# A change to a kernel

A Trainium2 kernel in Tile. Each change is traced through the code before it is run; then its result is given, and at the end why.

## The inputs

From the reference program:

~~~python
D_MODEL = 1024
BATCH = 1
SEQ = 256
DEPTH = 2
HEAD_DIM = 64
N_ATTN_HEADS = 8
N_KV_GROUPS = 2
GQA_RATIO = N_ATTN_HEADS // N_KV_GROUPS
ATTN_WIDTH = N_ATTN_HEADS * HEAD_DIM
N_MLP_GROUPS = 8
MLP_WIDTH = N_MLP_GROUPS * HEAD_DIM
MIX_WIDTH = ATTN_WIDTH + MLP_WIDTH
KV_WIDTH = N_KV_GROUPS * HEAD_DIM
N_BRANCH = 3
GATE_WIDTH = N_ATTN_HEADS * N_BRANCH
IN_SIZES = [ATTN_WIDTH] + [KV_WIDTH] * 6 + [GATE_WIDTH, MLP_WIDTH, MLP_WIDTH]
IN_WIDTH = ATTN_WIDTH + 6 * KV_WIDTH + GATE_WIDTH + 2 * MLP_WIDTH
ROT_DIM = HEAD_DIM // 4
ROPE_THETA = 500000.0
CMP_LEN = 32
CMP_STRIDE = 16
CMP_HIDDEN = 256
SEL_LEN = 64
N_SELECT = 16
WINDOW = 512
Q_BLOCK = 128
CHUNK = 128
D_FF = 2816
CONV_WIDTH = 3
PLE_DIM = 256
NORM_EPS = 1e-6
NEG = -1e30
FORCED = 1e9
kernel_name = "hybrid_nsa_gmlp_convffn_trunk"
_drawn_inputs = setup_inputs
def setup_inputs(seed: int = 0) -> dict:
    key = jax.random.key(seed)
    ks = jax.random.split(key, 32)
    L = DEPTH
    def nrm(k, shape, scale):
        return jax.random.normal(k, shape, dtype=jnp.float32) * scale
    def gain(k, shape):
        return 1.0 + nrm(k, shape, 0.05)
    return {
        "x": nrm(ks[0], (BATCH, SEQ, D_MODEL), 1.0),
        "p": nrm(ks[1], (DEPTH, BATCH, SEQ, PLE_DIM), 1.0),
        "pre_mix_g": gain(ks[2], (L, D_MODEL)),
        "w_in": nrm(ks[3], (L, D_MODEL, IN_WIDTH), D_MODEL ** -0.5),
        "cmp_pe": nrm(ks[4], (L, 2, CMP_LEN, HEAD_DIM), 0.1),
        "cmp_w1": nrm(ks[5], (L, 2, CMP_LEN * HEAD_DIM, CMP_HIDDEN), (CMP_LEN * HEAD_DIM) ** -0.5),
        "cmp_b1": nrm(ks[6], (L, 2, CMP_HIDDEN), 0.02),
        "cmp_w2": nrm(ks[7], (L, 2, CMP_HIDDEN, HEAD_DIM), CMP_HIDDEN ** -0.5),
        "cmp_b2": nrm(ks[8], (L, 2, HEAD_DIM), 0.02),
        "gmlp_ln_g": gain(ks[9], (L, MLP_WIDTH)),
        "gmlp_ln_b": nrm(ks[10], (L, MLP_WIDTH), 0.02),
        "gmlp_ws": nrm(ks[11], (L, N_MLP_GROUPS, CHUNK, CHUNK), 0.5 * CHUNK ** -0.5),
        "gmlp_bs": 1.0 + nrm(ks[12], (L, N_MLP_GROUPS, CHUNK), 0.1),
        "attn_out_g": gain(ks[13], (L, ATTN_WIDTH)),
        "mlp_out_g": gain(ks[14], (L, MLP_WIDTH)),
        "w_o": nrm(ks[15], (L, MIX_WIDTH, D_MODEL), MIX_WIDTH ** -0.5),
        "post_mix_g": gain(ks[16], (L, D_MODEL)),
        "pre_ffn_g": gain(ks[17], (L, D_MODEL)),
        "w_up": nrm(ks[18], (L, D_MODEL, 2 * D_FF), D_MODEL ** -0.5),
        "conv_w": nrm(ks[19], (L, CONV_WIDTH, 2 * D_FF), CONV_WIDTH ** -0.5),
        "conv_b": nrm(ks[20], (L, 2 * D_FF), 0.02),
        "w_down": nrm(ks[21], (L, D_FF, D_MODEL), D_FF ** -0.5),
        "post_ffn_g": gain(ks[22], (L, D_MODEL)),
        "ple_norm_g": gain(ks[23], (L, D_MODEL)),
        "w_ple_gate": nrm(ks[24], (L, D_MODEL, D_MODEL), D_MODEL ** -0.5),
        "w_ple_proj": nrm(ks[25], (L, PLE_DIM, D_MODEL), PLE_DIM ** -0.5),
    }
def setup_inputs(seed=0):
    import zlib
    import numpy as np
    out = dict(_drawn_inputs(seed))
    spreads = {}
    factors = {'cmp_b1': 3.416, 'gmlp_ln_g': 5.071, 'gmlp_ln_b': 23.874, 'ple_norm_g': 7.337}
    for name, (base, spread) in spreads.items():
        noise = np.random.default_rng([zlib.crc32(name.encode()), seed]).standard_normal(out[name].shape)
        drawn = base * np.exp(spread * noise) if base else spread * noise
        out[name] = __import__('jax').numpy.asarray(drawn.astype(out[name].dtype))
    for name, factor in factors.items():
        out[name] = (out[name] * factor).astype(out[name].dtype)
    return out
~~~

## The kernel

This version passes the check below. Parts that the changes do not touch are left out, as marked.

~~~python
from contextlib import ExitStack
import numpy as np
import concourse.bass as bass
import concourse.tile as tile
from concourse import mybir
from concourse._compat import with_exitstack
F32 = mybir.dt.float32
F32R = mybir.dt.float32r
BF = mybir.dt.bfloat16
AF = mybir.ActivationFunctionType
ALU = mybir.AluOpType
P = 128
L = 2
S = 256
D = 1024
# ... lines 16 to 21 left out
C_KV = list(range(512, 768)) + list(range(768, 896)) + list(range(1024, 1152))
C_Q = QCOLS
C_V = list(range(896, 1024)) + list(range(1152, 1280)) + [1280 + c for c in GCOLS]
C_U = list(range(1304, 1816))
C_G = list(range(1816, 2328))
PAR = {}
_o = 0
for _n, _w in (("bs", 8), ("pe", 32), ("b1", 4), ("conv_w", 132), ("conv_b", 44), ("w2", 256), ("b2", 128)):
    PAR[_n] = (_o, _w)
    _o += _w
# ... lines 32 to 34 left out
for _n, _w in (("pre_mix", 1024), ("ln_g", 512), ("ln_b", 512), ("mlp_out", 512), ("attn_out", 512),
               ("post_mix", 1024), ("pre_ffn", 1024), ("post_ffn", 1024), ("ple", 1024)):
    ROW[_n] = (_o, _w)
    _o += _w
NROW = _o
CST = {}
_o = 0
for _n, _w in (("cos", 32), ("sin", 32), ("ccos", 16), ("csin", 16), ("mask", 256), ("cmask", 32),
               ("cones", 32), ("blk", 8), ("fold", 128), ("ident", 128)):
    CST[_n] = (_o, _w)
# ... lines 45 to 54 stand in the diff
TAIL = 3
FFN = []
_d = 0
for _f in range(NF):
    FFN.append(("up", _f))
    if _f >= LAG and (_f - LAG) % 2 == 1 and _d < 11 - TAIL:
        FFN.append(("down", _d))
        _d += 1
FFN += [("down", i) for i in range(_d, 11)]
CHUNKS += [(k, 2048) for k in FFN]
CHUNKS += [(("gate", n, i), 2048) for n in range(2) for i in range(2)]
NCH = len(CHUNKS)
CIDX = {c[0]: i for i, c in enumerate(CHUNKS)}
COFF = []
_o = 0
for _l in range(L):
    for _k, _w in CHUNKS:
        COFF.append(_o)
        _o += P * _w
WTOT = _o
# ... lines 75 to 80 stand in the diff
    E = ctx.enter_context
    keep = E(tc.tile_pool(name="keep", bufs=1))
    rawp = E(tc.tile_pool(name="rawp", bufs=RAW_BUFS))
    hlp = E(tc.tile_pool(name="hlp", bufs=HL_BUFS))
    parp = E(tc.tile_pool(name="parp", bufs=2))
    mp = E(tc.tile_pool(name="mp", bufs=M_BUFS))
    x1p = E(tc.tile_pool(name="x1p", bufs=1))
    sm = E(tc.tile_pool(name="sm", bufs=16))
    psp = E(tc.tile_pool(name="psp", bufs=8, space=bass.MemoryType.PSUM))
    E(tc.manual_schedule())
    cnt = [0]
    def nm(s):
        cnt[0] += 1
        return f"{s}_{cnt[0]}"
    def m(cols=512, dt=F32):
        return mp.tile([P, cols], dt, tag="m", name=nm("m"))
    def ps():
        return psp.tile([P, 512], F32, tag="ps", name=nm("ps"))
    def small(c=1):
        return sm.tile([P, c], F32, tag=f"s{c}", name=nm("s"), bufs=16 if c < 8 else 6 if c < 48 else 2)
    raws, hls = {}, {}
    st = {"dma": 0, "split": 0, "part": 0, "old": 0, "tick": 0}
# ... lines 103 to 105 left out
    def emit_dma(parts=1):
# ... lines 107 to 109 left out
        w = CHUNKS[i % NCH][1]
        r = rawp.tile([P, 2048], F32, tag="raw", name=nm("raw"))
# ... lines 112 to 117 left out
    def split_high(parts=2):
        i = st["split"]
        w = CHUNKS[i % NCH][1]
        if st["part"] == 0:
            hls[i] = hlp.tile([P, 2, 2048], F32R, tag="hl", name=nm("hl"))
        j = st["part"]
        a, b = j * w // parts, (j + 1) * w // parts
        nc.scalar.activation(hls[i][:, 0, a:b], raws[i][:, a:b], AF.Copy)
        pend.append((i, a, b, j == parts - 1))
# ... lines 127 to 139 left out
    def tick(every=2):
        st["tick"] += 1
        if st["tick"] % every == 0:
            if pend:
                split_low()
            if can_split():
                split_high()
    def wget(l, key):
        i = l * NCH + CIDX[key]
        while st["split"] <= i:
            assert can_split(), (key, st)
            split_high()
        while pend and pend[0][0] <= i:
            split_low()
        return hls[i]
    def wdone(l, *keys):
        for key in keys:
            finished.add(l * NCH + CIDX[key])
        while st["old"] in finished:
            hls.pop(st["old"])
            st["old"] += 1
# ... lines 161 to 168 left out
    def load_row(l, name):
        o, w = ROW[name]
        g = [m() for _ in range(w // 512)]
        for i, v in enumerate(g):
            nc.sync.dma_start(v, rows[l, o + i * 512:o + (i + 1) * 512].partition_broadcast(P))
        return g
# ... lines 175 to 177 left out
    for _ in range(RAW_BUFS - 1):
        emit_dma()
    pt = load_par(0)
    def C(n):
        o, w = CST[n]
        return cs[:, o:o + w]
    ident = C("ident")
    nhalf = keep.tile([P, 1], F32, name="nhalf")
    nc.vector.memset(nhalf, -0.5)
    X0 = keep.tile([P, 2, 8, S], F32R, name="X0")
    kT = keep.tile([P, 2, 2, 528], F32R, name="kT")
    def load_ws(l):
        ws = [m(), m()]
        for i in range(2):
            nc.sync.dma_start(ws[i], wsT[l, :, i * 512:(i + 1) * 512])
            v = ws[i].rearrange("p (g t) -> p g t", g=4)
            nc.gpsimd.affine_select(v, v, pattern=[[0, 4], [1, P]], compare_op=ALU.is_ge, fill=0.0,
                                    base=0, channel_multiplier=-1)
        return ws
# ... lines 197 to 206 left out
        nc.gpsimd.tensor_tensor(r, v, nhalf, op=ALU.pow)
        return r
    def xpose(src, X, k0, t):
        b = ps()
        for c in range(4):
            nc.tensor.transpose(b[:, c * P:(c + 1) * P], src[:, c * P:(c + 1) * P], ident)
        bv = b.rearrange("p (k t) -> p k t", k=4)
        hi = X[:, 0, k0:k0 + 4, t * P:(t + 1) * P]
        nc.scalar.activation(hi, bv, AF.Copy)
        nc.vector.tensor_tensor(X[:, 1, k0:k0 + 4, t * P:(t + 1) * P], bv, hi.bitcast(F32), op=ALU.subtract)
    def mm3(o, X, k, t, w, start, stop):
        xh = X[:, 0, k, t * P:(t + 1) * P]
        xl = X[:, 1, k, t * P:(t + 1) * P]
        nc.tensor.matmul(o, xh, w[0], start=start, stop=False)
        nc.tensor.matmul(o, xh, w[1], start=False, stop=False)
        nc.tensor.matmul(o, xl, w[0], start=False, stop=stop)
    def norm_stat(t):
        ss = small(2)
# ... lines 225 to 227 left out
    def gained(t, g):
        y = [m(), m()]
        for n in range(2):
            nc.vector.tensor_tensor(y[n], h[:, t, n * 512:(n + 1) * 512], g[n], op=ALU.mult)
        return y
    def xpose2(y, X, t):
        for n in range(2):
            xpose(y[n], X, 4 * n, t)
    def post_update(t, banks, gb):
        ss = small(2)
        tmp = [m(), m()]
        for n in range(2):
            square_mean(banks[n], ss[:, n:n + 1])
            nc.vector.tensor_tensor(tmp[n], banks[n], gb[n], op=ALU.mult)
        r = rstd_of(ss, 2)
        for n in range(2):
            hv = h[:, t, n * 512:(n + 1) * 512]
            nc.vector.scalar_tensor_tensor(hv, tmp[n], r, hv, op0=ALU.mult, op1=ALU.add)
    def rope(v, n, cos, sin, p=P):
        ab = m()[:p, :n * 32].rearrange("p (s n d) -> p s n d", s=2, n=n)
        a, b = ab[:, 0], ab[:, 1]
        nc.vector.tensor_tensor(a, v[:, :, 0:16], cos.unsqueeze(1).to_broadcast([p, n, 16]), op=ALU.mult)
        nc.vector.tensor_tensor(b[:, :, 0:8], v[:, :, 8:16], sin[:, 0:8].unsqueeze(1).to_broadcast([p, n, 8]),
                                op=ALU.mult)
        nc.vector.tensor_tensor(b[:, :, 8:16], v[:, :, 0:8], sin[:, 8:16].unsqueeze(1).to_broadcast([p, n, 8]),
                                op=ALU.mult)
        nc.vector.tensor_tensor(v[:, :, 0:16], a, b, op=ALU.add)
    def trans(o, ap):
        k = ap.shape[0]
        nc.tensor.transpose(o, ap, ident[:k, :k])
    def G(n):
        o, w = PAR[n]
        return pt[:, o:o + w]
    xpose2(gained(0, g_in), X0, 0)
    rs = [norm_stat(0), None]
    y_in = gained(1, g_in)
    rs[1] = norm_stat(1)
# ... lines 265 to 285 stand in the diff
            v = d4(z)
            nc.scalar.activation(v[:, :, 0, :], o.rearrange("p (n d) -> p n d", n=8), AF.Copy, scale=rs[t])
            rope(v[:, n0:, 0, :], 8 - n0, C("cos")[:, t * 16:(t + 1) * 16], C("sin")[:, t * 16:(t + 1) * 16])
            nc.vector.tensor_copy(v[:, :, 1, :], v[:, :, 0, :])
        def k_trans(t, z):
            b = ps()
            for c in range(4):
                trans(b[:, c * P:(c + 1) * P], z[:, c * P:(c + 1) * P])
            b2 = ps()
            for gi in range(2):
                for i, br in enumerate((0, 1) if t == 0 else (1, 0)):
                    c = 4 + br * 2 + gi
                    trans(b2[:, (gi * 2 + i) * P:(gi * 2 + i + 1) * P], z[:, c * P:(c + 1) * P])
            bv = b.rearrange("p (c t) -> p c t", c=4)
            nc.scalar.activation(F[0:64, :, t * P:(t + 1) * P], bv[0:64], AF.Copy)
            if t == 0:
# ... lines 302 to 308 stand in the diff
            nc.vector.tensor_tensor(kT[:, 1, :, o0:o0 + 256], b2v, hi.bitcast(F32), op=ALU.subtract)
        q2 = [None, None]
        def q_trans(t, z):
            q2[t] = [m(512, F32R), m(512, F32R)]
            bs = [ps(), ps()]
            for i in range(8):
                trans(bs[i // 4][:, (i % 4) * P:(i % 4 + 1) * P], z[:, i * P:(i + 1) * P])
            for half in range(2):
# ... lines 317 to 338 stand in the diff
            v = m()
            nc.scalar.activation(v, o, AF.Gelu_apprx_tanh, scale=rs[t])
            return v
        def gmlp_ln(t, v):
            bst = small(6)
            nc.vector.bn_stats(bst, v)
            mv = small(2)
            nc.vector.bn_aggr(mv, bst)
            ve = small()
            nc.vector.tensor_scalar(ve, mv[:, 1:2], EPS, None, op0=ALU.add)
            r = small()
            nc.gpsimd.tensor_tensor(r, ve, nhalf, op=ALU.pow)
            nc.vector.tensor_scalar(v, v, mv[:, 0:1], r, op0=ALU.subtract, op1=ALU.mult)
            nc.vector.tensor_tensor(v, v, ln[0], op=ALU.mult)
            for i in range(2):
                nc.vector.tensor_tensor(
                    vn[i].rearrange("p (g c d) -> p g c d", g=4, c=2)[:, :, t, :],
                    v[:, i * 256:(i + 1) * 256].rearrange("p (g d) -> p g d", g=4),
                    ln[1][:, i * 256:(i + 1) * 256].rearrange("p (g d) -> p g d", g=4), op=ALU.add)
        def gmlp_u(t, o):
            ug[t] = m()
            nc.scalar.activation(ug[t], o, AF.Gelu_apprx_tanh, scale=rs[t])
        Xc = [None, None]
        def cmp_x(kv):
            xf = m()
            pe = G("pe")[:, kv * 16:(kv + 1) * 16]
            Xc[kv] = [m(512, F32R), m(512, F32R)]
            xv = xf.rearrange("p (e g n) -> p e g n", e=16, g=2)
            nc.gpsimd.memset(xv[:, :, :, 15:16], 0.0)
            for half in range(2):
                src = F[:, 2 * kv:2 * kv + 2, 16 * half:16 * half + 240].rearrange(
                    "p g (n e two) -> p e g n two", e=8, two=2)[:, :, :, :, 0]
                pv = pe[:, half * 8:(half + 1) * 8].unsqueeze(2).unsqueeze(3).to_broadcast([P, 8, 2, 15])
                nc.vector.tensor_tensor(xv[:, half * 8:(half + 1) * 8, :, 0:15], src, pv, op=ALU.add)
            for half in range(2):
                v = Xc[kv][half].rearrange("p (e s c) -> p e s c", e=8, s=2)
# ... lines 375 to 395 stand in the diff
            hh = m()
            for c in range(2):
                nc.tensor.matmul(o[:, c * P:c * P + n], y[0:64, c * P:(c + 1) * P], C("fold")[0:64, 0:n],
                                 start=True, stop=True)
            for c in range(2):
# ... lines 401 to 520 stand in the diff
                nc.scalar.activation(p[:, i * n:(i + 1) * n], sx[:, i * n:(i + 1) * n], AF.Exp, scale=-1.0,
                                     bias=mn[:, i:i + 1], accum_out=at["sums"][:, i * 8 + hp:i * 8 + hp + 1])
            at["p", hp] = p
        def att_T(t, hp):
            at = A[t]
            p = at.pop(("p", hp))
            nb = 2 if t == 0 else 4
            b = ps()
# ... lines 529 to 535 stand in the diff
            at["pt", hp] = pT_
        def att_V(t, hp):
            at = A[t]
            gi = hp % 2
            if hp % 4 == 0:
                at["ob"] = ps()
            ob = at["ob"]
            pT_ = at.pop(("pt", hp))
            for br in range(2):
                o = ob[:, br * 256 + (hp % 4) * 64:br * 256 + (hp % 4) * 64 + 64]
                c0 = br * 128 + gi * 64
                if t == 0:
                    nc.tensor.matmul(o, pT_[:, br * P:(br + 1) * P], zv[0][:, c0:c0 + 64], start=True, stop=True)
                else:
                    for i, kt in enumerate((1, 0)):
                        nc.tensor.matmul(o, pT_[:, (br * 2 + i) * P:(br * 2 + i + 1) * P], zv[kt][:, c0:c0 + 64],
                                         start=(i == 0), stop=(i == 1))
        def att_O(t, q0):
            at = A[t]
            ob = at["ob"]
            cf = small(8)
            cv = cf.rearrange("p (b n) -> p b n", b=2)
            sums = at["sums"].rearrange("p (b n) -> p b n", b=2)[:, :, q0:q0 + 4]
            nc.vector.reciprocal(cv, sums)
            gt = gate_of(t).rearrange("p (b n) -> p b n", b=3)[:, 1:3, q0:q0 + 4]
            nc.vector.tensor_tensor(cv, cv, gt, op=ALU.mult)
            tmp = m()
# ... lines 563 to 568 stand in the diff
            mx = small(8)
            nc.vector.tensor_reduce(mx, s3, axis=mybir.AxisListType.X, op=ALU.max)
            nc.vector.tensor_tensor(s3, s3, mx.unsqueeze(2).to_broadcast([P, 8, 16]), op=ALU.subtract)
            nc.scalar.activation(at["sc"][:, 0:128], at["sc"][:, 0:128], AF.Exp, scale=0.125)
            on = C("cones")[:, t * 16:(t + 1) * 16].unsqueeze(1).to_broadcast([P, 8, 16])
            nc.vector.tensor_tensor(s3, s3, on, op=ALU.mult)
            s8 = small(8)
            nc.vector.tensor_reduce(s8, s3, axis=mybir.AxisListType.X, op=ALU.add)
            nc.vector.tensor_scalar(s8, s8, 1e-30, None, op0=ALU.max)
            c8 = small(8)
            nc.vector.reciprocal(c8, s8)
            nc.vector.tensor_tensor(c8, c8, gate_of(t)[:, 0:8], op=ALU.mult)
            nc.vector.tensor_tensor(s3, s3, c8.unsqueeze(2).to_broadcast([P, 8, 16]), op=ALU.mult)
        def att_cmpT(t):
            at = A[t]
            b = ps()
            nc.tensor.transpose(b[:, 0:P], at["sc"][:, 0:128], ident)
            at["pc"] = m()
            nc.vector.tensor_copy(at["pc"][:, 0:P], b[:, 0:P])
# ... lines 588 to 594 stand in the diff
            half_stat(at["ao"], g_attn[0])
        def att_x(t):
            xpose(A.pop(t)["ao"], X1, 0, t)
        mixo = {}
        def wo_unit(t, k, n):
            if t not in mixo:
                mixo[t] = [ps(), ps()]
# ... lines 602 to 650 stand in the diff
            for n in range(2):
                for k in range(4):
                    wo_unit(t, k, n)
                    if t == 1 and n == 1 and k % 2 == 1:
                        wdone(l, ("wo", k // 2))
                    if ticks:
                        tick()
                    if (n, k) in hooks:
                        hooks[n, k]()
        def mix_update(t):
            post_update(t, mixo[t], gpost)
            r = norm_stat(t)
            y = [m(), m()]
            for n in range(2):
                nc.vector.scalar_tensor_tensor(y[n], h[:, t, n * 512:(n + 1) * 512], r, gffn[n],
                                               op0=ALU.mult, op1=ALU.mult)
            return y
        pf = m()
        nc.sync.dma_start(pf, pT[l])
        ph = m(512, F32R)
# ... lines 671 to 677 stand in the diff
                if k % 2 == 1 and n == 1:
                    wdone(l, ("wo", k // 2))
                tick()
                if (k, n) == (5, 1):
                    att_x(1)
        ya = mix_update(0)
        wo_attn(1)
        yb = mix_update(1)
        pp = {}
        W = wget(l, ("proj",))
        for t in range(2):
            if t == 1:
                xpose2(ya, X0, 0)
            for n in range(2):
                o = ps()
                for k in range(2):
                    xh = ph[:, k * 256 + t * P:k * 256 + (t + 1) * P]
                    xl = pl[:, k * 256 + t * P:k * 256 + (t + 1) * P]
                    c0 = k * 1024 + n * 512
                    hi, lo = W[:, 0, c0:c0 + 512], W[:, 1, c0:c0 + 512]
# ... lines 698 to 701 left out
                nc.scalar.activation(pp[t, n], o, AF.Copy, scale=0.5)
        wdone(l, ("proj",))
        xpose2(yb, X0, 1)
        gT = {}
        cw = G("conv_w")
        cb = G("conv_b")
        def up(f):
            W = wget(l, ("up", f))
            o = ps()
            for s in range(2):
                ov = o[:, s * 256:(s + 1) * 256]
                for k in range(8):
                    c0 = k * 256 + s * 128
                    hi, lo = W[:, 0, c0:c0 + 128], W[:, 1, c0:c0 + 128]
                    nc.tensor.matmul(ov, hi, X0[:, 0, k, :], start=(k == 0), stop=False)
                    nc.tensor.matmul(ov, hi, X0[:, 1, k, :], start=False, stop=False)
                    nc.tensor.matmul(ov, lo, X0[:, 0, k, :], start=False, stop=(k == 7))
                    if k % 2 == 1:
                        tick()
            wdone(l, ("up", f))
            c = m()
            for s in range(2):
                ci = s * NF + f
                nc.scalar.activation(c[:, s * 256:(s + 1) * 256], o[:, s * 256:(s + 1) * 256], AF.Identity,
                                     bias=cb[:, ci:ci + 1], scale=cw[:, 88 + ci:88 + ci + 1])
            for s in range(2):
                ci = s * NF + f
                cv = c[:, s * 256:(s + 1) * 256]
                ov = o[:, s * 256:(s + 1) * 256]
# ... lines 731 to 743 left out
        def down_unit(f, t, n):
            W = wget(l, ("down", f // 2))
            xh = gT[f][:, t * P:(t + 1) * P]
            xl = gT[f][:, 256 + t * P:256 + (t + 1) * P]
            c0 = (f % 2) * 1024 + n * 512
# ... lines 749 to 785 left out
        def gate(t, n, hooks={}):
            o = ps()
            for c in range(2):
                W = wget(l, ("gate", n, c))
# ... lines 790 to 808 left out
        gate(0, 1, hooks={3: lambda: xpose2(yp, X1, 1)})
        if l + 1 < L:
            y0 = gained(0, g_in)
            rs = [norm_stat(0), None]
        gate(1, 0)
        gate(1, 1, hooks={1: lambda: xpose2(y0, X0, 0)} if l + 1 < L else {})
        if l + 1 < L:
            y_in = gained(1, g_in)
# ... lines 817 to 823 left out
def _constants():
    c = np.zeros((P, NCST), np.float32)
    def put(n, a):
        o, w = CST[n]
        c[:a.shape[0], o:o + w] = a
# ... lines 829 to 832 left out
    ccos, csin = _rope_tables(n * 16 + 31)
# ... lines 834 to 872 left out
def _layout(inputs):
# ... lines 874 to 876 left out
        for i, (key, w) in enumerate(CHUNKS):
# ... lines 878 to 880 left out
    def put(l, n, v):
        o, w = PAR[n]
        par[l, :, o:o + w] = v
# ... lines 884 to 898 left out
def kernel(**inputs):
# ... lines 900 to 903 left out
    for name, a in _layout(inputs).items():
        arrays[f"in_{name}_dram"] = a
        args.append(nc.dram_tensor(f"in_{name}_dram", a.shape, mybir.dt.from_np(a.dtype), kind="ExternalInput").ap())
    args.append(nc.dram_tensor("out_0_dram", (S, D), F32, kind="ExternalOutput").ap())
# ... lines 908 to 911 left out
~~~

## The check

Each version is built for the chip and then run in the instruction-level simulator with its race detector on. The run must end, and the outputs must be finite and agree with the reference within bounds. A version can fail by a data race, a semaphore race, a deadlock, NaN or inf, wrong values, a read of memory that it has not written, or a refusal by the build. The simulator fills memory that was never written with NaN and refuses most reads of bytes that still belong to an earlier tile. Tile gives a tile its slot at its first write; tiles of one tag take their slots in the order in which the code first writes them, while other ready work may be reordered; a deadlock over slots is found when the kernel is built.

## Change 1, to the kernel above

~~~diff
--- before.py
+++ after.py
@@ -45,10 +45,11 @@
     _o += _w
 NCST = _o
 CHUNKS = []
-for _n in ("KV", "Q", "G"):
+for _n, _w in (("KV", 2048), ("Q", 2048), ("V", 1120)):
+    CHUNKS += [((_n, 0), _w), ((_n, 1), _w)]
+CHUNKS += [(("w1", kv, i), 2048) for kv in range(2) for i in range(2)]
+for _n in ("G", "U"):
     CHUNKS += [((_n, 0), 2048), ((_n, 1), 2048)]
-CHUNKS += [(("w1", kv, i), 2048) for kv in range(2) for i in range(2)]
-CHUNKS += [(("U", 0), 2048), (("U", 1), 2048), (("V", 0), 1120), (("V", 1), 1120)]
 CHUNKS += [(("wo", i), 2048) for i in (2, 3, 0, 1)]
 CHUNKS += [(("proj",), 2048)]
 LAG = 7
@@ -75,6 +76,10 @@
 HL_BUFS = 4
 RAW_BUFS = 3
 M_BUFS = 29
+QX = (3, 3)
+EL, TL, VL = 1, 2, 3
+EV = 4
+FL = ([1.6] * 12, [1.2] * 12)
 @with_exitstack
 def tile_trunk(ctx: ExitStack, tc: tile.TileContext, x, pT, wst, par, rows, wsT, cst, out):
     nc = tc.nc
@@ -265,21 +270,39 @@
     for l in range(L):
         early = x1p.tile([P, 4, 1024], F32, tag="x1", name=nm("early"))
         F = early[:, 0].rearrange("p (c t) -> p c t", c=4)
-        def win(key, t, w=512, ticks=True, hooks={}):
-            o = ps()
-            for c in range(2):
-                W = wget(l, (key, c))
-                for kk in range(4):
-                    k = c * 4 + kk
-                    mm3(o[:, :w], X0, k, t, (W[:, 0, kk * w:(kk + 1) * w], W[:, 1, kk * w:(kk + 1) * w]),
-                        k == 0, k == 7)
-                    if kk == 3 and t == 1:
-                        wdone(l, (key, c))
-                    if ticks:
-                        tick()
-                    if k in hooks:
-                        hooks[k]()
-            return o
+        def win(key, t, done, w=512, hooks={}):
+            box = []
+            def unit(k):
+                if k == 0:
+                    box.append(ps())
+                W = wget(l, (key, k // 4))
+                c0 = (k % 4) * w
+                mm3(box[0][:, :w], X0, k, t, (W[:, 0, c0:c0 + w], W[:, 1, c0:c0 + w]), k == 0, k == 7)
+                if k % 4 == 3 and t == 1:
+                    wdone(l, (key, k // 4))
+                if k == 7:
+                    done(box.pop())
+                if k in hooks:
+                    hooks[k]()
+            return [(w / 800.0, lambda k=k: unit(k)) for k in range(8)]
+        todo = []
+        due = [0.0, 0.0]
+        def run(units):
+            for c, u in units:
+                u()
+                due[1] += c
+                while due[1] >= 0.64:
+                    due[1] -= 0.64
+                    tick()
+        def fill(c):
+            due[0] += c
+            while todo and due[0] > 0:
+                due[0] -= todo[0][0]
+                run([todo.pop(0)])
+            due[0] = min(due[0], 0.0)
+        def drain():
+            fill(1e6)
+            due[0] = 0.0
         def d4(z):
             return z.rearrange("p (n s d) -> p n s d", n=8, s=2)
         def heads_evac(z, t, o, n0):
@@ -302,7 +325,7 @@
                 nc.scalar.activation(F[64:128, :, 0:127], bv[64:128, :, 1:128], AF.Copy)
             else:
                 nc.scalar.activation(F[64:128, :, 127:255], bv[64:128], AF.Copy)
-            o0 = 272 if t == 0 else 0
+            o0 = 256 if t == 0 else 0
             b2v = b2.rearrange("p (g c) -> p g c", g=2)
             hi = kT[:, 0, :, o0:o0 + 256]
             nc.scalar.activation(hi, b2v, AF.Copy)
@@ -317,22 +340,16 @@
                 qv = q2[t][half]
                 nc.scalar.activation(qv, bs[half], AF.Copy)
                 nc.vector.tensor_tensor(qv[64:128], bs[half][64:128], qv[64:128].bitcast(F32), op=ALU.subtract)
-        o = win("KV", 0)
-        zkv0 = early[:, 1]
-        heads_evac(zkv0, 0, o, 4)
-        o = win("Q", 0, hooks={3: lambda: xpose2(y_in, X0, 1)})
+        zkv = [early[:, 1], early[:, 2]]
+        zq = early[:, 3]
+        run(win("KV", 0, lambda o: heads_evac(zkv[0], 0, o, 4)))
+        run(win("Q", 0, lambda o: heads_evac(zq, 0, o, 0), hooks={QX[l]: lambda: xpose2(y_in, X0, 1)}))
         ln = load_row(l, "ln_g") + load_row(l, "ln_b")
-        k_trans(0, zkv0)
-        zq0 = early[:, 3]
-        heads_evac(zq0, 0, o, 0)
-        o = win("KV", 1)
-        q_trans(0, zq0)
-        zkv1 = early[:, 2]
-        heads_evac(zkv1, 1, o, 4)
-        o = win("Q", 1)
-        k_trans(1, zkv1)
-        zq1 = early[:, 3]
-        heads_evac(zq1, 1, o, 0)
+        k_trans(0, zkv[0])
+        run(win("KV", 1, lambda o: heads_evac(zkv[1], 1, o, 4)))
+        q_trans(0, zq)
+        run(win("Q", 1, lambda o: heads_evac(zq, 1, o, 0)))
+        k_trans(1, zkv[1])
         vn = [m(), m()]
         ug = [None, None]
         def gmlp_v(t, o):
@@ -375,21 +392,26 @@
                 sv = xf[:, half * 256:(half + 1) * 256].rearrange("p (e c) -> p e c", e=8)
                 nc.scalar.activation(v[:, :, 0, :], sv, AF.Copy)
                 nc.vector.tensor_tensor(v[:, :, 1, :], sv, v[:, :, 0, :].bitcast(F32), op=ALU.subtract)
+        yc = [None, None]
         def cmp_w1(kv):
-            o = ps()
-            for i in range(16):
-                W = wget(l, ("w1", kv, i // 8))
-                xs = Xc[kv][i // 8][:, (i % 8) * 64:(i % 8) * 64 + 64]
-                for s in range(2):
-                    nc.tensor.matmul(o[0:64, 0:256], xs, W[:, s, (i % 8) * 256:(i % 8) * 256 + 256],
-                                     start=(i == 0 and s == 0), stop=(i == 15 and s == 1))
-                if i % 8 == 7:
-                    wdone(l, ("w1", kv, i // 8))
-                if i % 2 == 1:
-                    tick()
-            y = m()
-            nc.scalar.activation(y[0:64, 0:256], o[0:64, 0:256], AF.Copy)
-            return y
+            box = []
+            def unit(j):
+                if j == 0:
+                    box.append(ps())
+                o = box[0]
+                for i in range(4 * j, 4 * j + 4):
+                    W = wget(l, ("w1", kv, i // 8))
+                    xs = Xc[kv][i // 8][:, (i % 8) * 64:(i % 8) * 64 + 64]
+                    for s in range(2):
+                        nc.tensor.matmul(o[0:64, 0:256], xs, W[:, s, (i % 8) * 256:(i % 8) * 256 + 256],
+                                         start=(i == 0 and s == 0), stop=(i == 15 and s == 1))
+                if j % 2 == 1:
+                    wdone(l, ("w1", kv, j // 2))
+                if j == 3:
+                    yc[kv] = m()
+                    nc.scalar.activation(yc[kv][0:64, 0:256], o[0:64, 0:256], AF.Copy)
+                    box.pop()
+            return [(0.86, lambda j=j: unit(j)) for j in range(4)]
         def cmp_hid(kv, y):
             o = ps()
             n = 32 if kv == 0 else 128
@@ -401,120 +423,51 @@
                 nc.scalar.activation(hh[:, c * P:c * P + n], o[:, c * P:c * P + n], AF.Gelu_apprx_tanh,
                                      bias=G("b1")[:, kv * 2 + c:kv * 2 + c + 1])
             return hh
-        cmp_x(0)
-        cmp_x(1)
-        o = win("G", 0)
-        q_trans(1, zq1)
-        v0 = gmlp_v(0, o)
-        y0 = cmp_w1(0)
-        o = win("G", 1)
-        v1 = gmlp_v(1, o)
-        hid0 = cmp_hid(0, y0)
-        ws = load_ws(l)
-        y1 = cmp_w1(1)
-        kc = m()
-        oc = ps()
-        for c in range(2):
-            nc.tensor.matmul(oc[0:32, 0:64], hid0[:, c * P:c * P + 32], G("w2")[:, c * 64:(c + 1) * 64],
-                             start=(c == 0), stop=(c == 1))
-        nc.vector.tensor_tensor(kc[0:32, 0:64], oc[0:32, 0:64], G("b2")[0:32, 0:64], op=ALU.add)
-        rope(kc[0:32, 0:64].rearrange("p (n d) -> p n d", n=1), 1, C("ccos")[0:32], C("csin")[0:32], p=32)
-        nc.vector.tensor_copy(kc[0:32, 64:128], kc[0:32, 0:64])
-        o = win("U", 0)
-        gmlp_u(0, o)
-        gmlp_ln(0, v0)
-        hid1 = cmp_hid(1, y1)
-        oc = ps()
-        trans(oc[:, 0:32], kc[0:32, 0:128])
-        ocv = oc[:, 0:32].rearrange("p (g n) -> p g n", g=2)
-        nc.scalar.activation(kT[:, 0, :, 256:272], ocv, AF.Copy)
-        nc.vector.tensor_tensor(kT[:, 1, :, 256:272], ocv, kT[:, 0, :, 256:272].bitcast(F32), op=ALU.subtract)
-        o = win("U", 1)
-        gmlp_u(1, o)
-        gmlp_ln(1, v1)
-        warm = small()
-        nc.scalar.activation(warm, nhalf, AF.Exp)
-        oc = ps()
-        for c in range(2):
-            nc.tensor.matmul(oc[:, 0:64], hid1[:, c * P:(c + 1) * P], G("w2")[:, 128 + c * 64:128 + (c + 1) * 64],
-                             start=(c == 0), stop=(c == 1))
-        vc = m()
-        nc.vector.tensor_tensor(vc[:, 0:64], oc[:, 0:64], G("b2")[:, 64:128], op=ALU.add)
-        vbd = m()
-        nc.vector.tensor_tensor(vbd.rearrange("p (b d) -> p b d", b=8),
-                                vc[:, 0:64].unsqueeze(1).to_broadcast([P, 8, 64]),
-                                C("blk").unsqueeze(2).to_broadcast([P, 8, 64]), op=ALU.mult)
         zv = [None, None]
         gates = small(48)
+        def gate_of(t):
+            return gates[:, t * 24:(t + 1) * 24]
         def v_evac(t, o):
             zv[t] = m()
             nc.scalar.activation(zv[t][:, 0:280], o[:, 0:280], AF.Copy, scale=rs[t])
-        o = win("V", 0, 280, ticks=False)
-        v_evac(0, o)
+            nc.scalar.activation(gate_of(t), zv[t][:, 256:280], AF.Tanh, scale=0.5)
+            nc.vector.tensor_scalar(gate_of(t), gate_of(t), 0.5, 0.5, op0=ALU.mult, op1=ALU.add)
         def half_stat(src, g):
             ss = small(2)
             square_mean(src, ss[:, 0:1])
             r = rstd_of(ss, 1)
             nc.vector.scalar_tensor_tensor(src, src, r, g, op0=ALU.mult, op1=ALU.mult)
-        mlp = [m(), m()]
-        g_mlp = load_row(l, "mlp_out")
-        g_attn = load_row(l, "attn_out")
-        for i in range(2):
-            o = ps()
-            for gg in range(4):
-                nc.tensor.matmul(o[:, gg * P:(gg + 1) * P], ws[i][:, gg * P:(gg + 1) * P],
-                                 vn[i][:, gg * P:(gg + 1) * P], start=True, stop=True)
-            ov = o.rearrange("p (g c d) -> p g c d", g=4, c=2)
-            bs = G("bs")[:, i * 4:(i + 1) * 4].unsqueeze(2).to_broadcast([P, 4, 64])
-            for t in range(2):
-                dst = mlp[t][:, i * 256:(i + 1) * 256].rearrange("p (g d) -> p g d", g=4)
-                nc.vector.tensor_tensor(dst, ov[:, :, t, :], bs, op=ALU.add)
-                nc.vector.tensor_tensor(dst, dst, ug[t][:, i * 256:(i + 1) * 256].rearrange("p (g d) -> p g d", g=4),
-                                        op=ALU.mult)
-        for t in range(2):
-            half_stat(mlp[t], g_mlp[0])
-        o = win("V", 1, 280, ticks=False)
-        v_evac(1, o)
-        for t in range(2):
-            nc.scalar.activation(gates[:, t * 24:(t + 1) * 24], zv[t][:, 256:280], AF.Tanh, scale=0.5)
-        nc.vector.tensor_scalar(gates, gates, 0.5, 0.5, op0=ALU.mult, op1=ALU.add)
-        def gate_of(t):
-            return gates[:, t * 24:(t + 1) * 24]
         A = {}
         def att_S(t, hp):
             gi = hp % 2
             if hp == 0:
-                A[t] = dict(sums=small(16), sc=m(), ao=m())
+                A[t] = dict(sums=small(16), ao=m())
             at = A[t]
             qq = q2[t][hp // 4][:, (hp % 4) * P:(hp % 4 + 1) * P]
-            kk = [kT[:, i, gi] for i in range(2)]
-            b0 = ps()
+            b = ps()
             sx = m()
             mn = small(2)
+            c0 = 256 if t == 0 else 0
+            for i in range(2):
+                nc.tensor.matmul(b[:, c0:512], qq, kT[:, i, gi, c0:512], start=(i == 0), stop=(i == 1))
             if t == 0:
-                for i in range(2):
-                    nc.tensor.matmul(b0[:, 0:272], qq, kk[i][:, 256:528], start=(i == 0), stop=(i == 1))
-                cof, srcs = 0, [b0[:, 16:144], b0[:, 144:272]]
+                srcs = [b[:, 256:384], b[:, 384:512]]
                 dst = [sx[:, 0:128], sx[:, 128:256]]
                 msk = C("mask")[:, 0:128]
             else:
-                b1 = ps()
-                for i in range(2):
-                    nc.tensor.matmul(b0[:, 0:272], qq, kk[i][:, 128:400], start=(i == 0), stop=(i == 1))
-                for i in range(2):
-                    rhs = bass.AP(tensor=kk[i].tensor, offset=kk[i].offset, ap=[list(kk[i].ap[0]), [400, 2], [1, 128]])
-                    nc.tensor.matmul(b1[:, 0:256].rearrange("p (b c) -> p b c", b=2), qq, rhs,
-                                     start=(i == 0), stop=(i == 1))
-                cof = 128
-                srcs = [b0[:, 0:288].rearrange("p (b c) -> p b c", b=2)[:, :, 0:128],
-                        b1[:, 0:256].rearrange("p (b c) -> p b c", b=2)]
+                win1 = b[:, 0:128]
+                srcs = [b[:, 128:384].rearrange("p (b c) -> p b c", b=2),
+                        bass.AP(tensor=win1.tensor, offset=win1.offset,
+                                ap=[list(win1.ap[0]), [384, 2], [1, 128]])]
                 dst = [sx[:, i * 256:(i + 1) * 256].rearrange("p (b c) -> p b c", b=2) for i in range(2)]
                 msk = C("mask").rearrange("p (b c) -> p b c", b=2)
             for i in range(2):
                 nc.vector.tensor_tensor_reduce(dst[i], srcs[i], msk, -0.125, 3e38, ALU.add, ALU.min,
                                                mn[:, i:i + 1])
-            nc.vector.tensor_tensor(at["sc"][:, hp * 16:(hp + 1) * 16], b0[:, cof:cof + 16],
-                                    C("cmask")[:, t * 16:(t + 1) * 16], op=ALU.add)
+            at["s", hp] = sx, mn
+        def att_E(t, hp):
+            at = A[t]
+            sx, mn = at.pop(("s", hp))
             n = 128 if t == 0 else 256
             p = m()
             for i in range(2):
@@ -529,7 +482,7 @@
             for i in range(nb):
                 nc.tensor.transpose(b[:, i * P:(i + 1) * P], p[:, i * P:(i + 1) * P], ident)
             pT_ = m()
-            if hp % 2:
+            if t == 0 or hp % 4 < EV:
                 nc.scalar.activation(pT_[:, 0:nb * P], b[:, 0:nb * P], AF.Copy)
             else:
                 nc.vector.tensor_copy(pT_[:, 0:nb * P], b[:, 0:nb * P])
@@ -563,6 +516,19 @@
             nc.vector.tensor_tensor(tmp.rearrange("p (n d) -> p n d", n=8), ob.rearrange("p (n d) -> p n d", n=8),
                                     cf.unsqueeze(2).to_broadcast([P, 8, 64]), op=ALU.mult)
             nc.vector.tensor_tensor(at["ao"][:, q0 * 64:q0 * 64 + 256], tmp[:, 0:256], tmp[:, 256:512], op=ALU.add)
+        def att_C(t):
+            at = A[t]
+            b = ps()
+            for hp in range(8):
+                qq = q2[t][hp // 4][:, (hp % 4) * P:(hp % 4 + 1) * P]
+                for i in range(2):
+                    nc.tensor.matmul(b[:, hp * 16:(hp + 1) * 16], qq, kT[:, i, hp % 2, 512:528],
+                                     start=(i == 0), stop=(i == 1))
+            at["sc"] = m()
+            nc.vector.tensor_tensor(at["sc"][:, 0:128].rearrange("p (h n) -> p h n", h=8),
+                                    b[:, 0:128].rearrange("p (h n) -> p h n", h=8),
+                                    C("cmask")[:, t * 16:(t + 1) * 16].unsqueeze(1).to_broadcast([P, 8, 16]),
+                                    op=ALU.add)
         def att_cmp(t):
             at = A[t]
             s3 = at["sc"][:, 0:128].rearrange("p (h n) -> p h n", h=8)
@@ -588,7 +554,7 @@
         def att_cmpV(t):
             at = A[t]
             at["oc"] = ps()
-            nc.tensor.matmul(at["oc"], at["pc"][:, 0:P], vbd, start=True, stop=True)
+            nc.tensor.matmul(at["oc"], at["pc"][:, 0:P], vbd[0], start=True, stop=True)
         def att_end(t):
             at = A[t]
             nc.vector.tensor_tensor(at["ao"], at["ao"], at["oc"], op=ALU.add)
@@ -602,49 +568,110 @@
             W = wget(l, ("wo", k // 2))
             c0 = (k % 2) * 1024 + n * 512
             mm3(mixo[t][n], X1, k, t, (W[:, 0, c0:c0 + 512], W[:, 1, c0:c0 + 512]), k == 4, k == 3)
-        fillers = [lambda k=k, n=n: wo_unit(0, k, n) for k in range(4, 8) for n in range(2)]
-        def fill(n=1):
-            for _ in range(n):
-                if fillers:
-                    fillers.pop(0)()
-                    tick()
-        seq = [(t, hp) for t in range(2) for hp in range(8)]
-        NS = len(seq)
-        TL, VL = 2, 4
-        for i in range(NS + VL):
-            if i < NS:
-                att_S(*seq[i])
-            if i == 3:
-                X1 = x1p.tile([P, 2, 8, S], F32R, tag="x1", name=nm("X1"))
-                for t in range(2):
-                    xpose(mlp[t], X1, 4, t)
-            if i == 16:
-                att_cmp(1)
-            if i >= 9:
-                fill()
-            if 0 <= i - VL < NS:
-                t, hp = seq[i - VL]
-                att_V(t, hp)
-                if hp % 4 == 3:
-                    att_O(t, hp - 3)
-            if 0 <= i - TL < NS:
-                att_T(*seq[i - TL])
-            if i == 10:
-                att_cmp(0)
-            for t, i0 in ((0, 12), (1, 17)):
-                if i == i0:
-                    att_cmpT(t)
-                if i == i0 + 1:
-                    att_cmpV(t)
-            if i == 14:
-                att_end(0)
-            if i == 17:
-                att_x(0)
-            if i < 9:
-                tick(1)
+        def steps(t, hooks, early_s=0):
+            for i in range(8 + VL):
+                if i < 8 and i >= early_s:
+                    att_S(t, i)
+                if 0 <= i - EL < 8:
+                    att_E(t, i - EL)
+                if i in hooks:
+                    hooks[i]()
+                fill(FL[t][i])
+                if 0 <= i - VL < 8:
+                    att_V(t, i - VL)
+                    if (i - VL) % 4 == 3:
+                        att_O(t, i - VL - 3)
+                if 0 <= i - TL < 8:
+                    att_T(t, i - TL)
+        kc = [None]
+        def cmp_k(hid):
+            kc[0] = m()
+            v = kc[0]
+            oc = ps()
+            for c in range(2):
+                nc.tensor.matmul(oc[0:32, 0:64], hid[:, c * P:c * P + 32], G("w2")[:, c * 64:(c + 1) * 64],
+                                 start=(c == 0), stop=(c == 1))
+            nc.vector.tensor_tensor(v[0:32, 0:64], oc[0:32, 0:64], G("b2")[0:32, 0:64], op=ALU.add)
+            rope(v[0:32, 0:64].rearrange("p (n d) -> p n d", n=1), 1, C("ccos")[0:32], C("csin")[0:32], p=32)
+            nc.vector.tensor_copy(v[0:32, 64:128], v[0:32, 0:64])
+        def cmp_kT():
+            oc = ps()
+            trans(oc[:, 0:32], kc[0][0:32, 0:128])
+            ocv = oc[:, 0:32].rearrange("p (g n) -> p g n", g=2)
+            nc.scalar.activation(kT[:, 0, :, 512:528], ocv, AF.Copy)
+            nc.vector.tensor_tensor(kT[:, 1, :, 512:528], ocv, kT[:, 0, :, 512:528].bitcast(F32), op=ALU.subtract)
+        vbd = [None]
+        def cmp_v(hid):
+            oc = ps()
+            for c in range(2):
+                nc.tensor.matmul(oc[:, 0:64], hid[:, c * P:(c + 1) * P], G("w2")[:, 128 + c * 64:128 + (c + 1) * 64],
+                                 start=(c == 0), stop=(c == 1))
+            vc = m()
+            nc.vector.tensor_tensor(vc[:, 0:64], oc[:, 0:64], G("b2")[:, 64:128], op=ALU.add)
+            vbd[0] = m()
+            nc.vector.tensor_tensor(vbd[0].rearrange("p (b d) -> p b d", b=8),
+                                    vc[:, 0:64].unsqueeze(1).to_broadcast([P, 8, 64]),
+                                    C("blk").unsqueeze(2).to_broadcast([P, 8, 64]), op=ALU.mult)
+        cmp_x(0)
+        gv = [None, None]
+        hid = [None, None]
+        def put(d, i, v):
+            d[i] = v
+        todo += win("V", 0, lambda o: v_evac(0, o), 280)
+        todo += win("V", 1, lambda o: v_evac(1, o), 280)
+        todo += cmp_w1(0) + cmp_w1(1)
+        todo += win("G", 0, lambda o: put(gv, 0, gmlp_v(0, o)))
+        steps(0, {1: lambda: q_trans(1, zq), 3: lambda: cmp_x(1)})
+        drain()
+        ws = load_ws(l)
+        g_mlp = load_row(l, "mlp_out")
+        g_attn = load_row(l, "attn_out")
+        run(win("G", 1, lambda o: put(gv, 1, gmlp_v(1, o)),
+                hooks={0: lambda: put(hid, 0, cmp_hid(0, yc[0])), 2: lambda: put(hid, 1, cmp_hid(1, yc[1])),
+                       3: lambda: gmlp_ln(0, gv[0]), 5: lambda: cmp_k(hid[0])}))
+        run(win("U", 0, lambda o: gmlp_u(0, o),
+                hooks={1: lambda: cmp_v(hid[1]), 2: lambda: cmp_kT(), 4: lambda: gmlp_ln(1, gv[1])}))
+        run(win("U", 1, lambda o: gmlp_u(1, o), hooks={3: lambda: att_S(1, 0), 5: lambda: att_S(1, 1)}))
+        def mixing(i):
+            o = ps()
+            for gg in range(4):
+                nc.tensor.matmul(o[:, gg * P:(gg + 1) * P], ws[i][:, gg * P:(gg + 1) * P],
+                                 vn[i][:, gg * P:(gg + 1) * P], start=True, stop=True)
+            ov = o.rearrange("p (g c d) -> p g c d", g=4, c=2)
+            bs = G("bs")[:, i * 4:(i + 1) * 4].unsqueeze(2).to_broadcast([P, 4, 64])
+            for t in range(2):
+                dst = mlp[t][:, i * 256:(i + 1) * 256].rearrange("p (g d) -> p g d", g=4)
+                nc.vector.tensor_tensor(dst, ov[:, :, t, :], bs, op=ALU.add)
+                nc.vector.tensor_tensor(dst, dst, ug[t][:, i * 256:(i + 1) * 256].rearrange("p (g d) -> p g d", g=4),
+                                        op=ALU.mult)
+        mlp = [m(), m()]
+        mixing(0)
+        mixing(1)
+        for t in range(2):
+            half_stat(mlp[t], g_mlp[0])
+        X1 = x1p.tile([P, 2, 8, S], F32R, tag="x1", name=nm("X1"))
+        def b0():
+            att_C(0)
+            att_cmp(0)
+        def b1():
+            for t in range(2):
+                xpose(mlp[t], X1, 4, t)
+            todo.extend([(0.64, lambda k=k, n=n: wo_unit(0, k, n)) for k in range(4, 8) for n in range(2)])
+        def b2():
+            att_cmpT(0)
+            att_C(1)
+        def b3():
+            att_cmpV(0)
+            att_end(0)
+        def b4():
+            att_cmp(1)
+        def b6():
+            att_x(0)
+            todo.extend([(0.64, lambda k=k, n=n: wo_unit(0, k, n)) for n in range(2) for k in range(4)])
+            att_cmpT(1)
+        steps(1, {0: b0, 1: b1, 2: b2, 3: b3, 4: b4, 6: b6, 8: lambda: att_cmpV(1)}, early_s=2)
         att_end(1)
-        fill(99)
-        fill(99)
+        drain()
         gpost = load_row(l, "post_mix")
         gffn = load_row(l, "pre_ffn")
         def wo_attn(t, ticks=True, hooks={}):
@@ -671,7 +698,6 @@
         pl = m(512, F32R)
         nc.scalar.activation(ph, pf, AF.Copy)
         nc.vector.tensor_tensor(pl, pf, ph.bitcast(F32), op=ALU.subtract)
-        wo_attn(0)
         for k in range(4, 8):
             for n in range(2):
                 wo_unit(1, k, n)
~~~

### Trace

1. The hunks, in order.
 - `CHUNKS` becomes KV, Q, V, w1, G, U, then the unchanged `wo`, `proj` and FFN entries. V keeps width 1120.
 - New constants are `QX`, `EL, TL, VL = 1, 2, 3`, `EV` and `FL`.
 - `win` now returns eight closures with a `box` for its bank. `run`, `fill` and `drain` execute a `todo` list.
 - kT: tile 0 moves from column 272 to 256.
 - `zq = early[:, 3]` serves both tiles, and the KV/Q order is rewritten.
 - `cmp_w1` becomes four units writing `yc[kv]`.
 - The straight-line block from `cmp_x(0)` on becomes functions and hooks. Gates move into `v_evac`.
 - `att_S` uses one bank. `att_E` and `att_C` are new.
 - `att_T` evacuates on ScalarE, and `att_cmpV` uses `vbd[0]`.
 - `steps` replaces the attention loop, and `wo_attn(0)` goes.

2. kT layout. Do any readers keep old columns? `k_trans` lays t=0 as branches (0, 1) and t=1 as (1, 0). The columns become 0:128 br1/t1, 128:256 br0/t1, 256:384 br0/t0, 384:512 br1/t0, 512:528 compressed. For t=0 `srcs = [b[:, 256:384], b[:, 384:512]]` is br0, br1. For t=1, `b[:, 128:384]` is br0 as (t1, t0). The hand-built AP `[384, 2], [1, 128]` reads 0:128 and 384:512, which is br1 as (t1, t0). The removed code had the same tile order (steps 144 and 400), and `att_V` still uses `(1, 0)`. The writers `kT[:, 0, :, 512:528]` and `kT[:, 1, :, 512:528]` match `att_C`'s read. Columns 0:528 are tiled without a hole.

3. Is the new score bank legal? `b[:, c0:512]` with c0 = 0 is 512 fp32, 2 KiB, which the Trainium skill's PSUM page gives as the limit of one matmul output. The group is start at i=0, stop at i=1. The AP's last element is 384 + 127 = 511, inside the row, and partitions come from dim 0. `tensor_tensor_reduce` takes one PSUM tensor and the SBUF mask. These operands hold up.

4. `att_C` opens eight groups in one bank, each with `start=(i == 0)`. Could one clear another's sum? Each group finishes both matmuls before the next starts, and `first_mm` clears bits, not data, per the Trainium skill's PSUM page. Columns hp*16 to hp*16+15 are disjoint. The add then has one PSUM input and a broadcast SBUF `cmask`, shape [P, 8, 16] on both sides. Values equal the former per-head add.

5. Does `att_V(0, 0)` at i=3 find `zv[0]`? V units cost 0.35 and `FL[0]` is 1.6. At i=0 five units run (due -0.15), at i=1 five more (-0.30). V tile 0 ends at unit 8, inside i=1, and its `done` writes `zv[0]` and its gates. At i=2 four run (-0.10). At i=3 two V units and the first w1(0) unit run. `att_V` at i=3 comes after that, and `att_O` first runs at i=6. The names are bound well ahead.

6. `cmp_w1(1)` needs `Xc[1]`, built by the i=3 hook. Continuing: i=4 runs two w1(0) units, i=5 the last w1(0) and the first w1(1), so two trips after the hook. At i=7 w1(1) finishes and G starts. `q_trans(1, zq)` at i=1 is ahead of any `att_S(1, …)`. The 11 trips (8+VL) fit 12 `FL` entries, and `drain` empties the rest, so `gv[0]` and both `yc` exist before window G 1.

7. Hooks in G 1, U 0 and U 1.
 - G 1: hid[0] at k=0, hid[1] at k=2, `gmlp_ln(0, gv[0])` at 3, `cmp_k` at 5.
 - U 0: `cmp_v` at 1, `cmp_kT` at 2, `gmlp_ln(1, gv[1])` at 4; gv[1] was set by G 1's k=7.
 - U 1: `att_S(1, 0)` creates `A[1]`, and `att_S(1, 1)` follows.
 `kc[0][0:32, 0:128]` has both halves written before its transpose. `vbd[0]` precedes both `att_cmpV` calls. With `early_s=2` neither score is issued twice, and `att_E(1, 0)` at i=1 pops an existing key.

8. Steps(1). b0: `att_C(0)`, `att_cmp(0)`. b2: `att_cmpT(0)`, `att_C(1)`. b3: `att_cmpV(0)`, `att_end(0)`; tile 0's `ao` was finished in steps(0). b4 and b6 do the same for t=1, trip 8 does its V part, and `att_O` for hp=7 falls at i=10, before `att_end(1)`. `att_x(0)` at b6 pops A[0] after its last use.

9. `wo` accumulation. b1 queues k=4..7 (start at k == 4) after the `mlp` transposes into X1. With `FL[1]` = 1.2 and cost 0.64, two units run on each of i=1..4, finishing all eight. b6 queues k=0..3 right after `att_x(0)`, ending at k == 3. `drain()` precedes `mix_update(0)`, so removing `wo_attn(0)` loses nothing.

10. Weight slots. Does any trip need more than `HL_BUFS = 4` live chunks? First use follows `CHUNKS`: KV, Q (four live, KV freed at t=1), V0, V1, w1, G, U, then wo 2, 3, 0, 1. When wo 1 is needed, wo 2 is the oldest unfinished: exactly four. U 1 finished both its chunks earlier. `wdone` for V, G and U comes only at t == 1. The body of `can_split` is left out; the consumption order gives it one new chunk at a time. V's c0 reaches 840 and ends at 1120, the chunk width.

11. `x1` has one slot. X1's first write is in b1. The readers of `early` are the `k_trans` calls, `q_trans(1, zq)` at steps(0) i=1 and `cmp_x(1)` at i=3, all issued earlier. `zq` is rewritten only after `q_trans(0, zq)`, a tracked write-after-read. No slot cycle appears.

12. Tag m, 29 slots. In G 1 the live set is about q2 4, ln 2, zv 2, ao 1, yc or hid 4, gv 2, ws 2, gains 2, vn 2, kc 1, or 22, plus scratch. In steps(0) it is about 23 with Xc 4 and the pipelined sx, p and pT. Before steps(1) it is near 20. PSUM in steps(1): mixo 2, ob 1, oc 1 and short-lived banks, below 8. `sums` needs two of six slots, `gates` one of two.

13. Remaining places. `att_T` copies on ScalarE from PSUM to SBUF, which that engine may do. The dropped `warm` fed nothing. Gate slices are scaled in place per tile before use. `put` is local, and `todo +=` stands in the defining scope.

14. Nothing found survives. The riskiest new access is the hand-built PSUM read with step 384; `nc.tensor.matmul(b[:, c0:512], qq, kT[:, i, gi, c0:512], …)` with c0 = 0 writes every column it reads. The left-out `can_split` and slot pressure leave some doubt. The forecast is that the check will be passed.

Verdict before the run: it passes the check (chance of passing: 87 in 100).

### Result

The version passed the check.

## Why change 1 passed

A near version read memory that it had not written, or went out of bounds:

~~~text
RuntimeError: Attempt to read data for sbuf tensor X1_205_999 (id: 164) accessed memory that's potentially conflicting with
  - early_23_145 (line 271, id: 31)
~~~

From that version to this one:

~~~diff
--- before.py
+++ after.py
@@ -657,4 +657,5 @@
             for t in range(2):
                 xpose(mlp[t], X1, 4, t)
+            todo.extend([(0.64, lambda k=k, n=n: wo_unit(0, k, n)) for k in range(4, 8) for n in range(2)])
         def b2():
             att_cmpT(0)
@@ -667,8 +668,6 @@
         def b6():
             att_x(0)
+            todo.extend([(0.64, lambda k=k, n=n: wo_unit(0, k, n)) for n in range(2) for k in range(4)])
             att_cmpT(1)
-        todo += [(0.64, lambda k=k, n=n: wo_unit(0, k, n)) for k in range(4, 8) for n in range(2)]
-        n_mlp = len(todo)
-        todo += [(0.64, lambda k=k, n=n: wo_unit(0, k, n)) for n in range(2) for k in range(4)]
         steps(1, {0: b0, 1: b1, 2: b2, 3: b3, 4: b4, 6: b6, 8: lambda: att_cmpV(1)}, early_s=2)
         att_end(1)
~~~

The place that could most easily have broken is the order between `wo_unit(0, k, n)` and the writes of `X1`, which takes the single `x1` slot from `early`. `b1` runs `xpose(mlp[t], X1, 4, t)` and only then extends `todo` with k=4..7. `b6` runs `att_x(0)` and only then queues k=0..3. `steps` calls the hook before `fill(FL[t][i])`, and `b0` queues nothing, so at i=0 `todo` is empty, and `due[0] = min(due[0], 0.0)` cancels the 1.2. Two units run on each of i=1..4, then two on each of i=6..9.

The near version filled `todo` before `steps(1, ...)`. With 1.2 per trip and 0.64 per unit, two units ran at i=0, one trip before `b1`. Likely the first, `wo_unit(0, 4, 0)`, made the reported read: its `mm3` read X1 while the bytes still belonged to `early`, the pair that the message names. Its k=0 and k=1 units for n=0 would also have run at i=4, before `att_x(0)` at i=6 (not run).

The deciding rule, from the check's text, is that a tile gets its slot at its first write and that most reads of an earlier tile's bytes are refused.

On a chip. No chip run of this version is shown, and a pass in the simulator leaves that open.

The trace in hindsight. Step 9 decided it: it counted two units on each of i=1..4 and placed the queueing after the transposes and after `att_x(0)`; the recount agrees.

Step 11 has one false list: "The readers of `early` are the `k_trans` calls, `q_trans(1, zq)` at steps(0) i=1 and `cmp_x(1)`". `cmp_x(0)`, `q_trans(0, zq)` and `heads_evac` (its `rope` and its copy) also read it, all issued before `b1`, so its conclusion stands.

Step 5's V and w1 counts recompute correctly. Step 10 rested on the left-out `can_split`, and step 12's slot totals were approximate; the pass settles both for the build and the simulator, as it does the step-384 PSUM read that the final step called riskiest.

To carry over. When work moves into a queue drained by a cost budget, run the budget by hand and check that each unit's reads are issued after the writes of the bytes it reads, above all in a tile that reuses a single slot.
